# A change to a kernel

A Trainium2 kernel in raw Bass. Each change is traced through the code before it is run; then its result is given, and at the end why.

## The inputs

From the reference program:

~~~python
D_MODEL = 2048
BATCH = 1
SEQ = 256
DEPTH = 1
MIX_WIDTH = D_MODEL
SSM_WIDTH = MIX_WIDTH // 2
SSM_GROUP = 16
SSM_GROUPS = SSM_WIDTH // SSM_GROUP
SSM_STATE = 64
DT_MIN = 1e-3
DT_MAX = 1e-1
QK_NOPE_DIM = 128
QK_ROPE_DIM = 64
V_HEAD_DIM = 128
MLA_WIDTH = MIX_WIDTH - SSM_WIDTH
MLA_HEADS = MLA_WIDTH // V_HEAD_DIM
Q_LORA_RANK = D_MODEL // 4
KV_LORA_RANK = D_MODEL // 8
ROPE_THETA = 10000.0
Q_BLOCK = 128
IN_WIDTH = SSM_WIDTH + Q_LORA_RANK + KV_LORA_RANK + QK_ROPE_DIM
D_FF = ((8 * D_MODEL // 3 + 255) // 256) * 256
CONV_WIDTH = 3
RMS_EPS = 1e-6
_first_inputs = first_inputs
_narrow_inputs = first_inputs
CHUNK = 64
HEAD_DIM = 64
D_SSD = D_MODEL
D_RWKV = D_MODEL
D_MIX = D_SSD + D_RWKV
SSD_HEADS = D_SSD // HEAD_DIM
SSD_GROUPS = 4
SSD_HPG = SSD_HEADS // SSD_GROUPS
SSD_STATE = 128
CONV_WIDTH_2 = 4
D_XBC = D_SSD + 2 * SSD_GROUPS * SSD_STATE
RWKV_HEADS = D_RWKV // HEAD_DIM
DECAY_LORA = 96
AAA_LORA = 96
GATE_LORA = 256
GATED_NORM_EPS = 1e-5
def setup_inputs(seed=0):
    out = dict(first_inputs(seed))
    for name, value in second_inputs(seed + 1).items():
        if name != "x":
            out[name + "_2"] = value
    return out
def setup_inputs(seed=0):
    import zlib
    import numpy as np
    out = dict(_drawn_inputs(seed))
    spreads = {}
    factors = {}
    for name, (base, spread) in spreads.items():
        noise = np.random.default_rng([zlib.crc32(name.encode()), seed]).standard_normal(out[name].shape)
        drawn = base * np.exp(spread * noise) if base else spread * noise
        out[name] = __import__('jax').numpy.asarray(drawn.astype(out[name].dtype))
    for name, factor in factors.items():
        out[name] = (out[name] * factor).astype(out[name].dtype)
    return out
~~~

## The kernel

This version passes the check below. Parts that the changes do not touch are left out, as marked.

~~~python
import math
from contextlib import ExitStack
import numpy as np
import concourse.bass as bass
from concourse import mybir
F32 = mybir.dt.float32
F32R = mybir.dt.float32r
I32 = mybir.dt.int32
ALU = mybir.AluOpType
ACT = mybir.ActivationFunctionType
X = mybir.AxisListType.X
MUL, ADD, SUB, MAX, MIN = ALU.mult, ALU.add, ALU.subtract, ALU.max, ALU.min
T = 256
TH = 128
# ... lines 15 to 20 left out
SCRATCH = 1024
BASE = SCRATCH + 128
NTOT = 57040
NARENA = NTOT - RAW * SLOT - 2 * CUT * PIECE
# ... lines 25 to 31 stand in the diff
            ("norm1_g_2", 16), ("dw0", 24), ("dw1", 24), ("dw2", 24), ("dw3", 24),
            ("ssd_conv_b_2", 24), ("ssd_norm_g_2", 16), ("mu_r", 16), ("mu_k", 16), ("mu_v", 16),
            ("mu_wd", 1), ("mu_ad", 1), ("mu_gd", 2), ("rwkv_w0_2", 16), ("rwkv_a0_2", 16),
            ("rwkv_k_k_2", 16), ("rwkv_k_a_2", 16), ("rwkv_r_k_2", 16), ("rwkv_gn_w_2", 16),
# ... lines 36 to 67 left out
    def wait_ge(self, sem, value):
        if value > self.seen.get(sem.name, 0):
            self.seen[sem.name] = value
            self.e.wait_ge(sem, value)
# ... lines 72 to 121 left out
    for _ in g:
        next(g, None)
        yield
def timed(*items):
    n = 0
    for begin, g in items:
        while n < begin:
            n += 1
            yield
        for _ in g:
            n += 1
            yield
AFTER, PAIRS, ROUNDS, STEPS = 24, 56, 20, 100
def second_mixer(main, block, tail, after, *early):
    def heads(e):
        return timed(*((PAIRS + ROUNDS * b + 5 * e, chain(block(2 * b + e, 0), block(2 * b + e, 1))) for b in range(8)))
# ... lines 138 to 144 stand in the diff
    outs = timed(*((OPEN + 6 * c + 9, output(c)) for c in range(8)))
    run(mix((main, 1), (pairs[0], 1), (pairs[1], 1), (ahead, 1), (outs, 1), (setup, 1)))
SHARED = (1, 3, 6, 9, 11, 13)
CLOSING = PAIRS + 8 * ROUNDS + 12
def last_mixer(main, quad, turn, norm, *more):
    quads = [timed(*((8 * j + 4 * p, quad(2 * j + p)) for j in range(4))) for p in range(2)]
    norms = timed(*((36 + 3 * g, norm(g)) for g in range(4)))
    run(mix(*((g, 1) for g in more), (main, 1), (quads[0], 1), (quads[1], 1), (timed((3, turn)), 1), (norms, 1)))
def run(*gens):
    for g in gens:
        for _ in g:
            pass
class Weights:
    def __init__(self, d):
        self.d, self.loads, self.pieces, self.ends, self.tiles = d, [], [], {}, 0
        self.whole, self.cutting, self.place = set(), [], {}
    def load(self, src, n, whole=False):
# ... lines 162 to 176 left out
        self.t0, self.nt, self.k0, self.step, self.wide, self.whole = t0, nt, k0, step, wide, whole
# ... lines 178 to 236 left out
def program(nc, d, out):
    with ExitStack() as ctx:
# ... lines 239 to 251 left out
        top = [0]
        def alloc(*shape, dt=F32):
            n = int(np.prod(shape))
            o = top[0]
            top[0] += (n + 7) // 8 * 8
            assert top[0] <= NARENA, top[0]
            return shaped(at(o, n, dt), shape)
        def within(o, *shape, dt=F32):
            return shaped(at(o, int(np.prod(shape)), dt), shape)
# ... lines 261 to 277 left out
        s5_pe, s5_v, s5_a, s5_g = (signal(f"s5_{e}") for e in ("pe", "dve", "act", "pool"))
# ... lines 279 to 302 left out
        def C(name, a=0, b=None):
            o, n = CST_AT[name]
            return cst[:, o + a:o + (n if b is None else b)]
# ... lines 306 to 311 left out
        ident, ones, blk = C("ident"), C("ones"), C("blk")
# ... lines 313 to 317 left out
        base = top[0]
        hno = top[0]
# ... lines 320 to 326 left out
        s5 = {n: alloc(32) for n in ("dt", "mag", "phi", "kf", "r", "sn", "cs", "sh", "ar", "ai", "den",
                                     "zr", "zi", "t1", "t2", "are", "mag2")}
        Cz = [alloc(32, 32) for _ in range(2)]
        Bw = [alloc(8, 128) for _ in range(2)]
        xsq = within(top[0], 16, T)
        Bw1 = [alloc(8, 128) for _ in range(2)]
        Cz1 = [alloc(32, 32) for _ in range(2)]
        K0 = alloc(8, 128)
        tabs = [[alloc(NB, TH) for _ in range(2)] for _ in range(2)]
# ... lines 336 to 346 stand in the diff
        cqn = within(hno2, 4, T)
        ckn = within(hno2 + 2048, 2, T)
        kz = within(hno2 + 3072, 2, T)
        pt2 = [(within(hno2 + 512 * n, T), within(hno2 + 512 * n + T, T)) for n in range(4)]
        y = u
        wzo = top[0]
        wz = [tuple(alloc(2, 2, TH) for _ in range(3)) for _ in range(2)]
        aB = [within(wzo, 32, 32), within(wzo + 1024, 32, 32)]
        t1_, t2_ = within(wzo + 2048, 32, 16), within(wzo + 2560, 32, 16)
        qn, kn = hn[:, 0:8, :], hn[:, 8:16, :]
        qpo = top[0]
        qp = alloc(4, T)
        Bc = [within(qpo, 32, 16), within(qpo + 512, 32, 16)]
        o = h[:, 8:16, :]
        vt = h[:, 0:8, :].rearrange("p (a b) c -> p a (b c)", a=2)
        pos = within(qpo, T)
        pf_ = within(qpo + T, 2 * T)
# ... lines 364 to 371 left out
        top[0] = ffo + 2 * 22 * T
        cvs = [alloc(2, T) for _ in range(4)]
        sums = [alloc(T) for _ in range(4)]
        top[0] = ffo + 2 * 22 * T
# ... lines 376 to 379 left out
        top[0] = ffo
# ... lines 381 to 412 left out
        m3, bm, s32 = C("m3"), C("bm"), C("s32")
# ... lines 414 to 425 left out
        top[0] = mark
        z = alloc(16, T)
        assert top[0] <= bufo + 2 * 2560
        top[0] = bufo + 3 * 2560
# ... lines 430 to 509 left out
        def square_of(N, i):
            if N in N_ssd:
                return (*sqb, spare, rl)[i]
            return xsq[:, i, :] if N is N_attn else (xb3 if N is N_two else sqb)[(N.q0 + i) % 2]
        def total_of(N):
            return sqb if N is N_mla else (spare, xb3[2])
# ... lines 516 to 519 left out
        def weight_of(N, i):
            return w12[:, i:i + 1] if N is N_two else W(N.weight[0], N.weight[1] + i)
# ... lines 522 to 524 left out
            return raw[:, r * SLOT + o:r * SLOT + o + n], (ld_raw[r], 16 * (i // RAW + 1))
        def hi_of(j):
            return cut[weights.place[j] % CUT][:, 0:weights.pieces[j][2]]
        def lo_of(j):
# ... lines 529 to 535 stand in the diff
            e = math.floor(math.log2(rest))
            q_ = math.floor(rest / 2.0 ** (e - bits + 1)) * 2.0 ** (e - bits + 1)
            PC.append(q_)
            rest -= q_
        PC.append(float(np.float32(rest)))
        scale = float((128 + 64) ** -0.5)
        def tensor_program(pe):
            def linear(L, rhs, ready, *begin, free=(), done=None):
                for w in begin:
                    pe.wait_ge(*w)
                for what, t, kc, at_ in L.walk():
# ... lines 547 to 552 left out
                    elif what == "tile" and n >= len(L.banks):
# ... lines 554 to 593 left out
            def add_total(N):
                pe.wait_ge(*(mla_g if N is N_mla else glu_g)["sum", 7])
                pe.matmul(banks[N.bank][:, 0:T], ones, total_of(N)[0], start=True, stop=True).then_inc(
                    *sum_pe((N.id,)))
            def add_sums(*Ns):
                for N in Ns:
                    pe.wait_ge(*norm_g["add", N.q0 + 15])
                    pe.matmul(banks[N.bank][:, 0:T], ones, SUMMED[N.id], start=True, stop=True).then_inc(
# ... lines 602 to 645 left out
            def s5_pair(c, p):
# ... lines 647 to 800 left out
            def solve(b):
                for e in range(2):
                    pe.wait_ge(*wkv_v["prep", 2 * b + e])
                for j in range(4):
                    hf, i = j // 2, 2 * b + j % 2
                    for e in range(2):
                        R = HALVES[e]
# ... lines 808 to 941 left out
            def turn_dt():
                R = slice(96, 128)
# ... lines 944 to 1044 left out
        def vector_program(v):
# ... lines 1046 to 1091 left out
            def low(N):
# ... lines 1093 to 1106 left out
            def both_rates(*ready):
# ... lines 1108 to 1120 left out
                v.reciprocal(ms, rl).then_inc(*norm_v(("rm",)))
                yield
                v.wait_ge(*norm_v["rm"])
# ... lines 1124 to 1165 left out
            def sincos(sig, ang, kf, r, cs, sh, act, name):
                v.tensor_scalar(kf, ang, 1.0 / (2 * math.pi), MAGIC, MUL, ADD).then_inc(*sig())
                v.wait_ge(*sig.last)
                v.tensor_scalar(kf, kf, MAGIC, None, SUB).then_inc(*sig())
                v.wait_ge(*sig.last)
                v.scalar_tensor_tensor(out=r, in0=kf, scalar=-PC[0], in1=ang, op0=MUL, op1=ADD).then_inc(*sig())
                for c in PC[1:]:
                    v.wait_ge(*sig.last)
                    v.scalar_tensor_tensor(out=r, in0=kf, scalar=-c, in1=r, op0=MUL, op1=ADD).then_inc(*sig())
                v.wait_ge(*sig.last)
                v.tensor_scalar(r, r, 3.1415925, -3.1415925, MIN, MAX).then_inc(*sig((name, "angle")))
# ... lines 1177 to 1180 left out
                v.tensor_scalar(cs, sh, -2.0, 1.0, MUL, ADD).then_inc(*sig((name, "cos")))
            def s5_first():
                k = s5
                v.wait_ge(*s5_a["dt"])
                v.tensor_tensor(k["t1"], WR("lr"), k["dt"], MUL).then_inc(*s5_v(("lrdt",)))
                v.tensor_tensor(k["phi"], WR("li"), k["dt"], MUL).then_inc(*s5_v(("phi",)))
            def s5_params():
# ... lines 1188 to 1193 stand in the diff
                v.tensor_tensor(k["ai"], k["mag"], k["sn"], MUL).then_inc(*s5_v())
                v.tensor_tensor(k["mag2"], k["mag"], k["mag"], MUL).then_inc(*s5_v(("a",)))
                v.wait_ge(*s5_v.last)
                v.tensor_scalar(k["ar"], k["are"], -1.0, None, ADD).then_inc(*s5_v())
                v.tensor_tensor(k["den"], WR("lr"), WR("lr"), MUL).then_inc(*s5_v())
                v.tensor_tensor(k["t1"], WR("li"), WR("li"), MUL).then_inc(*s5_v())
                v.wait_ge(*s5_v.last)
                v.tensor_tensor(k["den"], k["den"], k["t1"], ADD).then_inc(*s5_v())
# ... lines 1202 to 1205 left out
                v.tensor_tensor(k["t1"], k["ar"], WR("lr"), MUL).then_inc(*s5_v())
                v.tensor_tensor(k["t2"], k["ai"], WR("li"), MUL).then_inc(*s5_v())
                v.wait_ge(*s5_v.last)
                v.tensor_tensor(k["t1"], k["t1"], k["t2"], ADD).then_inc(*s5_v())
                v.wait_ge(*s5_v.last)
                v.tensor_tensor(k["zr"], k["t1"], k["den"], MUL).then_inc(*s5_v())
                v.wait_ge(*s5_v.last)
                v.tensor_tensor(k["t1"], k["ai"], WR("lr"), MUL).then_inc(*s5_v())
                v.tensor_tensor(k["t2"], k["ar"], WR("li"), MUL).then_inc(*s5_v())
                v.wait_ge(*s5_v.last)
                v.tensor_tensor(k["t1"], k["t1"], k["t2"], SUB).then_inc(*s5_v())
                v.wait_ge(*s5_v.last)
                v.tensor_tensor(k["zi"], k["t1"], k["den"], MUL).then_inc(*s5_v())
# ... lines 1219 to 1222 left out
            def s5_ab():
# ... lines 1224 to 1233 left out
                v.tensor_tensor(t1_, t1_, t2_, SUB).then_inc(*s5_v(("ab", 1)))
                v.tensor_tensor(t3, Bc[0], aim, MUL).then_inc(*s5_v())
# ... lines 1236 to 1241 left out
                v.tensor_tensor(t3, t3, t2_, ADD).then_inc(*s5_v(("ab",)))
                v.wait_ge(*s5_v["ab"])
                v.tensor_tensor(t2_, Cc[0], ni, MUL).then_inc(*s5_v())
                v.tensor_tensor(Ch[0], Cc[0], zr, MUL).then_inc(*s5_v())
                yield
                v.tensor_tensor(Ch[1], Cc[1], nr, MUL).then_inc(*s5_v(("c", 1)))
                v.wait_ge(*s5_v["c", 1])
                v.tensor_tensor(Ch[1], Ch[1], t2_, ADD).then_inc(*s5_v(("c", 2)))
                v.wait_ge(*s5_a["ab"])
                v.tensor_tensor(t1_, Cc[1], ni, MUL).then_inc(*s5_v(("c", 3)))
                yield
                v.wait_ge(*s5_v["c", 3])
                v.tensor_tensor(Ch[0], Ch[0], t1_, ADD).then_inc(*s5_v(("cz",)))
                v.wait_ge(*s5_v["cz"])
# ... lines 1256 to 1258 left out
                v.tensor_tensor(t3, Ch[1], are, MUL).then_inc(*s5_v())
                v.wait_ge(*s5_v["c", 4])
                v.tensor_tensor(t1_, t1_, t2_, ADD).then_inc(*s5_v(("c", 5)))
                v.wait_ge(*s5_v["c", 5])
                v.tensor_tensor(t2_, Ch[0], aim, MUL).then_inc(*s5_v(("c", 6)))
# ... lines 1264 to 1283 stand in the diff
                                banks[4][:, 0:256].rearrange("p (c o) -> p c o", c=8).unsqueeze(2).broadcast_to(
# ... lines 1285 to 1337 stand in the diff
                wa, wb, wc = wz[k % 2]
                cb, sb_ = (tabs[c % 2][n][:, 2 * p:2 * p + 2, :].unsqueeze(2).broadcast_to([128, 2, 2, TH])
# ... lines 1340 to 1347 stand in the diff
                v.tensor_tensor(wb, bk, sb_, MUL).then_inc(*s5_v(("bu", k)))
                yield
                v.wait_ge(*s5_g["c1", k])
                for r in range(2):
                    for e in range(2):
                        j = 4 * c + 2 * p + e
                        mg = s5["mag2"][:, j:j + 1].broadcast_to([128, TH])
# ... lines 1355 to 1361 left out
                v.wait_ge(*s5_g["c", k])
                v.tensor_tensor(wa[:, :, 0, :], wb[:, :, 0, :], wc[:, :, 1, :], SUB).then_inc(*s5_v(("st", k)))
                yield
            def s5_output(c):
                v.wait_ge(*s5_pe["y", 2 * c + 1])
                if c:
                    v.wait_ge(*s5_a["y", c - 1])
# ... lines 1369 to 1373 left out
            def angles():
                v.wait_ge(ld_pos, 16)
                v.tensor_copy(pos, posi[:, 0:2 * T:2]).then_inc(*mla_v())
                v.wait_ge(*mla_v.last)
                v.tensor_scalar(pos, pos, C("ifr"), None, MUL).then_inc(*mla_v())
                v.wait_ge(*mla_v.last)
                yield from sincos(mla_v, pos, ak, ar_, csn, ash, mla_a, "rope")
                yield
# ... lines 1382 to 1390 left out
            def head(i):
# ... lines 1392 to 1398 left out
                v.scalar_tensor_tensor(out=sa[:, 0:n], in0=banks[b][:, 0:n], scalar=-scale,
                                       in1=C("zc", 128 - 128 * hf, 256), op0=MUL, op1=SUB).then_inc(*mla_v())
# ... lines 1401 to 1408 left out
            def mla():
# ... lines 1410 to 1415 left out
                def turn_q(t):
                    if t == 0:
                        norm_rate(N_kv)
                    elif t == 2:
                        rope(0, kpe)
                        v.wait_ge(*mla_v.last)
                        for e in range(2):
                            v.tensor_scalar(kz[:, e, :], kpe, C("kp", e, e + 1), None, MUL).then_inc(
# ... lines 1424 to 1486 left out
            def small(t):
                raw_shift(L_sm, t, bank_of(L_sm, t))
                if t == 0:
                    R = slice(96, 128)
# ... lines 1491 to 1497 left out
            def steps_dt():
                R = slice(96, 128)
# ... lines 1500 to 1536 left out
                v.tensor_tensor_scan(cs_[R, :], C("ones", 0, 1)[R, :].broadcast_to([32, T]), p, 0.0, MUL,
                                     ADD).then_inc(*dt_v(("cs",)))
# ... lines 1539 to 1552 left out
                v.tensor_tensor_scan(s3, C("rm"), s1, 0.0, MUL, ADD).then_inc(*wkv_v(("cum", i)))
# ... lines 1554 to 1612 left out
            def block(i, hf):
# ... lines 1614 to 1642 left out
                for e in range(2):
                    R = HALVES[e]
# ... lines 1645 to 1649 left out
                for c in range(4):
                    R, sn = HALVES[0], sbd[2 * e_ + (c + 1) % 2]
# ... lines 1652 to 1737 left out
                    v.tensor_tensor(cbm[:, g, 0:256], b[:, 0:256], C("cm"), MUL).then_inc(*ssd_v())
                    v.tensor_tensor(cbm[:, g, 256:384], b[:, 256:384], C("cm", 0, 128), MUL).then_inc(
                        *ssd_v(("cb", g)))
# ... lines 1741 to 1752 left out
            def quad(q):
                yield
                for i in (2 * q, 2 * q + 1):
# ... lines 1756 to 1760 left out
                    for e in range(2):
                        hd, x = 2 * i + e, e * T
                        v.tensor_scalar(w[:, e, 0:256], b[:, x:x + T], csT[:, 0, hd:hd + 1], 0.0, SUB, MIN).then_inc(
# ... lines 1764 to 1767 left out
                for i in (2 * q, 2 * q + 1):
# ... lines 1769 to 1771 left out
                    v.tensor_tensor(w, w, cbm[:, i // 4, :].unsqueeze(1).broadcast_to([128, 2, 384]), MUL).then_inc(
# ... lines 1773 to 1785 left out
            def halves_of_y():
                for n in range(2):
                    for i in range(8 * n, 8 * n + 8, 2):
                        v.wait_ge(*ssd_a["vv", i])
                        v.tensor_tensor(vvr[:, 1, i, :], yl[:, i, :], vvr[:, 0, i, :].bitcast(F32), SUB).then_inc(
# ... lines 1791 to 1809 left out
            def setup():
                yield from s5_params()
                ab = s5_ab()
                next(ab)
                factors()
                yield
# ... lines 1816 to 1827 stand in the diff
            for i in range(16):
                v.wait_ge(ld_x[i // 4], 16)
                low(N_attn)(i)
# ... lines 1831 to 1834 left out
            first_mixer(chain(first_layer(), paired(mla()), flight(head, 16, 4), paired(mla_out())), setup(),
                        s5_pair, s5_tables, s5_output)
# ... lines 1837 to 1839 left out
            gates = Lag(L_glu, glu, low(N_ssm))
            run(linear(L_glu, gates))
            gates.tail()
            out = Lag(L_out2, rated(N_ssm, "ssm", L_out2), lambda t: None, low(N_ffn))
# ... lines 1844 to 1889 left out
        def scalar_program(a):
            cuts = [0]
            def cut_to(j):
                while cuts[0] < min(j, len(weights.pieces)):
# ... lines 1894 to 1901 left out
                    a.activation(hi_of(k), src, ACT.Copy).then_inc(*hi_a(("hi", k)))
# ... lines 1903 to 1910 left out
            def square(N, i, *ready):
# ... lines 1912 to 1924 left out
                a.activation(square_of(N, i), N.chunks[i], ACT.Square).then_inc(*norm_a(("sq", q)))
            def high(N, i):
                a.activation(N.outs[i][0], N.chunks[i], ACT.Copy, scale=weight_of(N, i)).then_inc(
# ... lines 1928 to 1938 left out
            def norm_highs(N):
                for i in range(N.nk):
                    if isinstance(N.outs[i], tuple):
                        a.wait_ge(*norm_v["x", N.x0 + i])
                        a.activation(N.outs[i][0], xb3[(N.x0 + i) % 3], ACT.Copy).then_inc(*norm_a(("hi", N.x0 + i)))
            def copy_out(dst, bank, L, t, *name):
                a.wait_ge(*lin_pe["tile", L.number(t)])
                a.activation(dst, banks[bank][:, 0:T], ACT.Copy).then_inc(*ev_a(name))
            def s5_params():
                k = s5
                a.activation(k["dt"], WR("ldt"), ACT.Exp).then_inc(*s5_a(("dt",)))
                a.wait_ge(*s5_v["lrdt"])
                a.activation(k["mag"], k["t1"], ACT.Exp).then_inc(*s5_a(("mag",)))
            def first_squares():
                k = s5
                for n in range(5):
                    if n == 1:
                        a.wait_ge(*s5_v["phi", "angle"])
                        a.activation(k["sn"], k["r"], ACT.Sin).then_inc(*s5_a())
                        a.activation(k["sh"], k["r"], ACT.Sin, scale=0.5).then_inc(*s5_a(("phi", "half")))
                    else:
                        for i in range(4 * max(n - 1, 0), 4 * max(n - 1, 0) + 4):
                            a.activation(xsq[:, i, :], h[:, i, :], ACT.Square).then_inc(
                                *norm_a(("sq", N_attn.q0 + i)))
                    yield
            def weighted_x():
                for i in range(16):
                    a.wait_ge(*norm_a["sq", N_attn.q0 + i])
                    a.wait_ge(*norm_v["lo", N_attn.x0 + i])
                    a.activation(h[:, i, :], h[:, i, :], ACT.Copy, scale=W("attn_norm_w", i)).then_inc(
                        *norm_a(("xw", i)))
                    if i % 6 == 5:
                        yield
                yield
            def blocks(pairs, name):
                for dst, src in pairs:
                    for e, R in enumerate(HALVES):
                        a.activation(dst[R, :, 16 * e:16 * e + 16], src[R, :, :], ACT.Copy).then_inc(
                            *s5_a(*([(name,)] if dst is pairs[-1][0] and e else [])))
            def s5_ab():
                a.wait_ge(*s5_g["zero", 0])
# ... lines 1980 to 1982 left out
            def s5_transposed():
                for r in range(2):
                    for n in range(2):
                        a.wait_ge(*s5_pe["abT", r, n])
                        a.activation(Bw1[r][:, 4 * n:4 * n + 4, :].rearrange("p a b -> p (a b)"),
                                     banks[4 + 2 * r + n][:, :], ACT.Copy).then_inc(*s5_a(("abT", r, n)))
                yield
            def s5_cz():
                a.wait_ge(*s5_v["cz"])
                blocks(((Cz[0], Ch[0]), (Cz[1], Ch[1])), "cz")
                yield
            def s5_ca():
                a.wait_ge(*s5_g["zero", 1])
                a.wait_ge(*s5_v["ca"])
                blocks(((Cz1[0], t1_), (Cz1[1], t3)), "ca")
                yield
            def s5_output(c):
                a.wait_ge(*s5_v["s", c])
# ... lines 2001 to 2026 stand in the diff
                yield
                yield
                yield
                a.wait_ge(*mla_v["rope", "angle"])
                a.activation(ssn, ar_, ACT.Sin).then_inc(*mla_a())
                a.activation(ash, ar_, ACT.Sin, scale=0.5).then_inc(*mla_a(("rope", "half")))
                yield
            def head(i):
# ... lines 2035 to 2039 left out
                a.activation(sa[:, 0:n], sa[:, 0:n], ACT.Exp, bias=s4[:, 0:1], scale=-1.0,
# ... lines 2041 to 2045 left out
                a.activation(dg4[i % 4], ident, ACT.Copy, scale=s4[:, 3:4]).then_inc(*mla_a(("dg", i)))
# ... lines 2047 to 2051 left out
                a.activation(sb_[:, 0:n], banks[b][:, 0:n], ACT.Copy).then_inc(*mla_a(("pT", i)))
                yield
                a.wait_ge(*mla_pe["o", i])
                a.activation(o[:, hd, hf * 128:(hf + 1) * 128], banks[b][:, 0:128], ACT.Copy).then_inc(
                    *mla_a(("o", i)))
            def mla():
# ... lines 2058 to 2071 left out
                for hf in range(2):
                    for n in range(2):
                        a.wait_ge(*lin_pe["uv", hf, n])
                        a.activation(vt[:, hf, n * 512:(n + 1) * 512], banks[n][:, :], ACT.Copy).then_inc(
                            *ev_a(("v", hf, n)))
                    yield
            def mla_out():
# ... lines 2079 to 2088 left out
                def cut_y(t):
                    if t < 14 and t % 2:
                        a.wait_ge(*s5_a["y", t // 2])
                        a.activation(hnr[:, 0, t // 2, :], y[:, t // 2, :], ACT.Copy).then_inc(*glu_a(("yhi", t // 2)))
                yield from linear(L_out, cut_y)
            def squaring(L, *key):
                Ns, key = key[0], key[1:]
                def chunk(t):
                    for N in Ns:
                        square(N, t, res_v[(*key, t)])
                    if Ns[0] is N_last and t in SHARED:
                        a.wait_ge(*norm_a.last)
                        a.activation(h[:, t, :], h[:, t, :], ACT.Copy, scale=W("norm_f_g_2", t)).then_inc(
# ... lines 2102 to 2110 left out
            def conv(t):
# ... lines 2112 to 2117 left out
                a.activation(s, sums[t % 4], ACT.Identity, bias=W("ffn_conv_b", j + 44 * val),
                             scale=W("cw2", j + 44 * val)).then_inc(*ffn_a(("id", t)))
# ... lines 2120 to 2175 left out
            def steps_dt():
                R = slice(96, 128)
# ... lines 2178 to 2191 left out
            def prep(i):
# ... lines 2193 to 2205 left out
                a.activation(pb[:, :, 1:33], s3.rearrange("p (a b) -> p a b", b=32), ACT.Exp,
                             scale=-math.exp(-0.5)).then_inc(*wkv_a())
# ... lines 2208 to 2223 left out
            def block(i, hf):
# ... lines 2225 to 2247 left out
                for c in range(4):
                    R, sn = HALVES[1], sbd[2 * e_ + (c + 1) % 2]
# ... lines 2250 to 2272 left out
            def convolved(L, dst):
                def weighted(t):
# ... lines 2275 to 2279 left out
                    a.activation(cvb[t % 2], shp[t % 2], ACT.Identity, bias=W("ssd_conv_b_2", t),
                                 scale=W("dw3", t)).then_inc(*ssd_a(("id", t)))
# ... lines 2282 to 2329 left out
            def halves_of_y():
                a.wait_ge(ld_y, 16)
                for n in range(2):
                    a.wait_ge(*lin_pe["piece", L_z.place[15, 8 * n + 7][0]])
                    for i in range(8 * n, 8 * n + 8):
                        a.activation(vvr[:, 0, i, :], yl[:, i, :], ACT.Copy).then_inc(*ssd_a(("vv", i)))
# ... lines 2336 to 2356 left out
                high(N_attn, i)
                if i == 7:
                    cut_to(1)
# ... lines 2360 to 2367 stand in the diff
            a.activation(hnr[:, 0, 7, :], y[:, 7, :], ACT.Copy).then_inc(*glu_a(("yhi", 7)))
            def glu(t):
                a.wait_ge(*lin_pe["tile", L_glu.number(t)])
                if t >= 2:
                    a.wait_ge(*glu_v["y2", t - 2])
                a.activation(sqb[t % 2], banks[t % 4][:, 0:T], ACT.Sigmoid, bias=W("ssm_b_glu", t)).then_inc(
# ... lines 2374 to 2427 left out
            a.activation(rl, banks[5][:, 0:T], ACT.Copy).then_inc(*last_a(("rate",)))
        def pool_program(g):
            def linear(L, done=None):
                for what, t, kc, at_ in L.walk():
                    if what == "done" and done:
                        done(t)
                    elif what == "step":
                        yield
            def norm(N):
                for i in range(N.nk):
                    if isinstance(N.outs[i], tuple) and N.on_pool(i):
                        x = N.x0 + i
# ... lines 2440 to 2464 stand in the diff
                sb_ = tabs[c % 2][1][:, 2 * p:2 * p + 2, :].unsqueeze(2).broadcast_to([128, 2, 2, TH])
                yield
                g.wait_ge(*s5_v["bu", k])
                g.tensor_tensor(wc[:, :, 0, :], wa[:, :, 0, :], wb[:, :, 1, :], ADD).then_inc(*s5_g())
                g.tensor_tensor(wc[:, :, 1, :], wa[:, :, 1, :], wb[:, :, 0, :], SUB).then_inc(*s5_g(("c1", k)))
# ... lines 2470 to 2476 stand in the diff
                g.wait_ge(*s5_g["c", k])
                g.tensor_tensor(wa[:, :, 1, :], wb[:, :, 1, :], wc[:, :, 0, :], ADD).then_inc(*s5_g(("st", k)))
                yield
# ... lines 2480 to 2509 left out
            def cut_y(t):
                if t < 14 and t % 2:
                    g.wait_ge(*glu_a["yhi", t // 2])
                    g.tensor_tensor(hnr[:, 1, t // 2, :], y[:, t // 2, :], hnr[:, 0, t // 2, :].bitcast(F32),
                                    SUB).then_inc(*glu_g(("ylo", t // 2)))
# ... lines 2515 to 2517 left out
            def conv(t):
                if t % 2:
# ... lines 2520 to 2526 left out
                    g.tensor_tensor(far[:, 1, j % 22, :], s[:, 1, :], far[:, 0, j % 22, :].bitcast(F32), SUB).then_inc(*ffn_g(("lo", j)))
            def gate_up(t):
                if t % 2:
                    j = t // 2
                    g.wait_ge(*ffn_a["hi2", j])
                    g.tensor_tensor(far[:, 1, j % 22, :], cvs2[j % 4], far[:, 0, j % 22, :].bitcast(F32), SUB).then_inc(*ffn_g(("lo2", j)))
            def small(t):
                if t > 1:
                    g.wait_ge(*wkv_a["gd", t - 2])
                    g.tensor_tensor(gdr[:, 1, t - 2, :], scr[5], gdr[:, 0, t - 2, :].bitcast(F32), SUB).then_inc(
                        *wkv_g(("gd", t - 2)))
            def solve(b):
# ... lines 2539 to 2545 left out
                for r in range(31):
# ... lines 2547 to 2549 left out
                    g.tensor_tensor(prod, XB[:, r + 1:32, r:r + 1].broadcast_to([128, n, r + 1]),
                                    XX[:, r:r + 1, 0:r + 1].broadcast_to([128, n, r + 1]), MUL).then_inc(*wkv_g())
# ... lines 2552 to 2556 left out
            def main():
                yield from linear(L_sm, small)
                for b in range(8):
                    if b == 0:
                        g.wait_ge(*norm_v["lo", N_two.x0 + 15])
                        for q in (XA, *gt, *bkx, *sbd):
                            g.memset(q, 0.0).then_inc(*wkv_g(*([("zero",)] if q is sbd[-1] else [])))
# ... lines 2564 to 2578 left out
            def after(b):
                yield from flight(lambda i: iter(range(7)), 2, 2)
                yield
                yield from solve(b)
            for q in (*Cz, *aB):
                g.memset(q, 0.0).then_inc(*s5_g(*([("zero", 0)] if q is aB[1] else [])))
            g.wait_ge(*norm_pe["sq", N_attn.q0 + 15])
# ... lines 2586 to 2592 stand in the diff
            def glu(t):
                g.wait_ge(*glu_v["y2", t])
                sum_squares(glu_g, N_ssm, t)
            run(linear(L_glu, glu))
# ... lines 2597 to 2602 left out
            for i in range(1, 16, 2):
                g.wait_ge(*ssd_a["vv", i])
                g.tensor_tensor(vvr[:, 1, i, :], yl[:, i, :], vvr[:, 0, i, :].bitcast(F32), SUB).then_inc(
# ... lines 2606 to 2616 left out
        def sync_program(s):
# ... lines 2618 to 2639 left out
            for r in range(2):
                s.dma_start(Cc[r], d[("cre", "cim")[r]]).then_inc(ld_c[r], 16)
# ... lines 2642 to 2677 left out
def constants():
    c = np.zeros((128, NCST), np.float32)
    def put(name, v):
        o, n = CST_AT[name]
        c[:, o:o + n] = v
# ... lines 2683 to 2692 left out
    put("perm", perm)
# ... lines 2694 to 2696 left out
    put("m3", np.concatenate([incl, strict, incl], 1))
    put("s32", (p[:, None] % 32) < np.arange(32)[None])
    put("bm", same)
    put("bm4", p[:, None] // 32 == np.arange(4)[None])
    zc = np.zeros((128, 256), np.float32)
    zc[:, 128:] = np.where(p[None] <= p[:, None], 0.0, np.finfo(np.float32).min)
    put("zc", zc)
    cm = np.ones((128, 256))
    cm[:, 0:128] = p[:, None] <= p[None]
    put("cm", cm)
    put("kp", np.stack([p < 64, p >= 64], 1))
# ... lines 2708 to 2713 stand in the diff
    return np.ascontiguousarray(w.reshape(K // 128, 128, N // M, M).transpose(2, 1, 0, 3)).reshape(
        N // M, 128, K // 128 * M)
def layout(x):
# ... lines 2717 to 2723 left out
    def put(name, v):
        o, n = VEC_AT[name]
        vec[:, o:o + n] = v
# ... lines 2727 to 2817 left out
~~~

## The check

Each version is built for the chip and then run in the instruction-level simulator with its race detector on. The run must end, and the outputs must be finite and agree with the reference within bounds. A version can fail by a data race, a semaphore race, a deadlock, NaN or inf, wrong values, a read of memory that it has not written, or a refusal by the build. The simulator fills memory that was never written with NaN and refuses most reads of bytes that still belong to an earlier tile.

## Change 1, to the kernel above

~~~diff
--- before.py
+++ after.py
@@ -25,7 +25,10 @@
 HALVES = (slice(0, 64), slice(64, 128))
 NB = 4
 CST_COLS = [("ident", 128), ("ones", 128), ("blk", 128), ("perm", 128), ("m3", 384), ("s32", 32),
-            ("bm", 128), ("bm4", 4), ("zc", 256), ("cm", 256), ("kp", 2), ("ifr", 1), ("rm", 256)]
+            ("bm", 128), ("bm4", 4), ("zc", 256), ("cm", 256), ("kp", 2), ("ifr", 1), ("rm", 256),
+            ("ramp", 128), ("magic", 1)]
+MAGIC = 12582912.0
+TURN = 6.283185
 VEC_COLS = [("attn_norm_w", 16), ("mla_q_norm_w", 4), ("mla_kv_norm_w", 2), ("ssm_out_norm_w", 8),
             ("mla_out_norm_w", 8), ("ffn_norm_w", 16), ("cw0", 88), ("cw1", 88), ("cw2", 88),
             ("ffn_conv_b", 88), ("final_norm_w", 16), ("ssm_d", 8), ("ssm_b_glu", 8),
@@ -138,7 +141,7 @@
     tails = timed(*((PAIRS + ROUNDS * (i // 2 + 1) + 5 * (i % 2), tail(i)) for i in range(16)))
     afters = timed(*((AFTER + ROUNDS * b, after(b)) for b in range(8)))
     run(mix((main, 5), (heads(0), 1), (heads(1), 1), (tails, 1), (afters, 1), *((g, 1) for g in early)))
-OPEN = 17
+OPEN = 14
 def first_mixer(main, setup, pair, tables, output):
     pairs = [timed(*((OPEN + 6 * c + 3 * p, pair(c, p)) for c in range(8))) for p in range(2)]
     ahead = timed(*((OPEN + 6 * c + 1, tables(c + 1)) for c in range(7)))
@@ -336,11 +339,8 @@
         o_ = top[0]
         bT = [cq.rearrange("p a (b c) -> p (a b) c", c=32), within(o_ - 1024, 32, 32)]
         Ch = [within(o_ - 2048, 32, 16), within(o_ - 1536, 32, 16)]
-        pwc, pws = alloc(8, 32), alloc(8, 32)
-        t3 = within(top[0], 32, 16)
-        tmpA, tmpB = alloc(NB, 64), alloc(NB, 64)
-        low_cs, low_sn = alloc(32, 16), alloc(32, 16)
-        Cc = [low_cs, low_sn]
+        t3 = alloc(32, 16)
+        Cc = [alloc(32, 16) for _ in range(2)]
         dg4 = [alloc(128) for _ in range(4)]
         hn = within(hno, 16, T)
         hno2 = hno + 4096
@@ -529,7 +529,6 @@
             return cut[weights.place[j] % CUT][:, PIECE:PIECE + weights.pieces[j][2]]
         def nrhs(kc):
             return hnr[:, :, kc, :]
-        MAGIC = 12582912.0
         PC = []
         rest = 2 * math.pi
         for bits in (8, 8, 10):
@@ -1188,6 +1187,7 @@
                 k = s5
                 v.wait_ge(*s5_v["phi"])
                 yield from sincos(s5_v, k["phi"], k["kf"], k["r"], k["cs"], k["sh"], s5_a, "phi")
+                s5_turns()
                 v.wait_ge(*s5_v.last)
                 v.wait_ge(*s5_a["mag"])
                 v.tensor_tensor(k["are"], k["mag"], k["cs"], MUL).then_inc(*s5_v())
@@ -1264,20 +1264,15 @@
                 yield
                 v.wait_ge(*s5_v["c", 6])
                 v.tensor_tensor(t3, t3, t2_, SUB).then_inc(*s5_v(("ca",)))
-            def s5_powers():
+            def s5_turns():
                 k = s5
-                v.tensor_copy(pwc[:, 0, :], k["cs"]).then_inc(*s5_v())
-                v.tensor_copy(pws[:, 0, :], k["sn"]).then_inc(*s5_v())
-                for n in range(7):
-                    v.wait_ge(*s5_v.last)
-                    v.tensor_tensor(k["t1"], pwc[:, n, :], pwc[:, n, :], MUL).then_inc(*s5_v())
-                    v.tensor_tensor(k["t2"], pws[:, n, :], pws[:, n, :], MUL).then_inc(*s5_v())
-                    v.wait_ge(*s5_v.last)
-                    v.tensor_tensor(pwc[:, n + 1, :], k["t1"], k["t2"], SUB).then_inc(*s5_v())
-                    v.scalar_tensor_tensor(out=pws[:, n + 1, :], in0=pwc[:, n, :], scalar=2.0, in1=pws[:, n, :],
-                                           op0=MUL, op1=MUL).then_inc(*s5_v(("pw", n + 1)))
-                    if n in (2, 6):
-                        yield
+                v.wait_ge(*s5_v["phi", "angle"])
+                v.tensor_scalar(k["kf"], k["r"], 1.0 / math.pi, MAGIC, MUL, ADD).then_inc(*s5_v())
+                v.wait_ge(*s5_v.last)
+                v.tensor_scalar(k["kf"], k["kf"], MAGIC, None, SUB).then_inc(*s5_v())
+                v.wait_ge(*s5_v.last)
+                v.scalar_tensor_tensor(out=k["kf"], in0=k["r"], scalar=1.0 / math.pi, in1=k["kf"], op0=MUL,
+                                       op1=SUB).then_inc(*s5_v(("turns",)))
             def s5_k0():
                 v.wait_ge(*s5_pe["k0"])
                 v.tensor_tensor(K0.rearrange("p c (q o) -> p c q o", q=4),
@@ -1285,53 +1280,12 @@
                                     [128, 8, 4, 32]),
                                 C("bm4").unsqueeze(1).unsqueeze(3).broadcast_to([128, 8, 4, 32]), MUL).then_inc(
                     *s5_v(("k0",)))
-            def s5_low():
-                v.wait_ge(*s5_v["pw", 7])
-                v.wait_ge(*s5_v["c", 3])
-                v.wait_ge(*s5_a["ca"])
-                v.memset(low_cs[:, :, 0:1], 1.0).then_inc(*s5_v())
-                v.memset(low_sn[:, :, 0:1], 0.0).then_inc(*s5_v())
-                for lv in range(4):
-                    n = 1 << lv
-                    ecb = pwc[:, lv + 1, :].unsqueeze(2).broadcast_to([128, 32, n])
-                    esb = pws[:, lv + 1, :].unsqueeze(2).broadcast_to([128, 32, n])
-                    a, b = low_cs[:, :, 0:n], low_sn[:, :, 0:n]
-                    co, si = low_cs[:, :, n:2 * n], low_sn[:, :, n:2 * n]
-                    ta, tb = (q.rearrange("p a b -> p (a b)")[:, 0:32 * n].rearrange("p (g n) -> p g n", g=32)
-                              for q in (tmpA, tmpB))
-                    v.wait_ge(*s5_v.last)
-                    v.tensor_tensor(co, a, ecb, MUL).then_inc(*s5_v())
-                    v.tensor_tensor(ta, b, esb, MUL).then_inc(*s5_v())
-                    v.tensor_tensor(si, b, ecb, MUL).then_inc(*s5_v())
-                    v.tensor_tensor(tb, a, esb, MUL).then_inc(*s5_v())
-                    v.wait_ge(*s5_v.last)
-                    v.tensor_tensor(si, si, tb, ADD).then_inc(*s5_v())
-                    v.tensor_tensor(co, co, ta, SUB).then_inc(*s5_v(*([("low",)] if lv == 3 else [])))
-                    if lv:
-                        yield
             def s5_tables(c):
                 tc, tsn = tabs[c % 2]
-                G = slice(NB * c, NB * c + NB)
-                v.wait_ge(*s5_v["low"])
-                if c >= 2:
-                    v.wait_ge(*s5_g["c", 2 * c - 3])
-                for lv in range(4, 7):
-                    n = 1 << lv
-                    ecb = pwc[:, lv + 1, G].unsqueeze(2).broadcast_to([128, NB, n])
-                    esb = pws[:, lv + 1, G].unsqueeze(2).broadcast_to([128, NB, n])
-                    a, b = (low_cs[:, G, :], low_sn[:, G, :]) if lv == 4 else (tc[:, :, 0:n], None)
-                    co = tc[:, :, n:2 * n]
-                    v.wait_ge(*s5_v.last)
-                    if lv > 4:
-                        v.wait_ge(*s5_a["low", c])
-                    v.tensor_tensor(co, a, ecb, MUL).then_inc(*s5_v())
-                    if lv == 4:
-                        v.tensor_tensor(tmpA[:, :, 0:n], b, esb, MUL).then_inc(*s5_v())
-                    else:
-                        v.wait_ge(*s5_a["ta", c, lv])
-                    v.wait_ge(*s5_v.last)
-                    v.tensor_tensor(co, co, tmpA[:, :, 0:n], SUB).then_inc(*s5_v(("co", c, lv)))
-                    yield
+                v.wait_ge(*s5_a["whole", c])
+                v.scalar_tensor_tensor(out=tc, in0=tsn, scalar=MAGIC, in1=tc, op0=SUB, op1=SUB).then_inc(
+                    *s5_v(("part", c)))
+                yield
             def s5_pair(c, p):
                 k = 2 * c + p
                 bk = b45.rearrange("p (j x) -> p j x", j=2)[:, :, 0:T].rearrange("p j (r t) -> p j r t", r=2)
@@ -1340,8 +1294,7 @@
                            for n in range(2))
                 yield
                 v.wait_ge(*s5_pe["bu", k])
-                v.wait_ge(*s5_v["co", c, 6])
-                v.wait_ge(*s5_g["si", c, 6])
+                v.wait_ge(*s5_a["tab", c])
                 if k >= 2:
                     v.wait_ge(*s5_pe["y", k - 2])
                 v.tensor_tensor(wa, bk, cb, MUL).then_inc(*s5_v())
@@ -1816,12 +1769,11 @@
                 yield from rate(N_attn)
                 next(ab)
                 yield from ab
-                yield from s5_powers()
                 s5_k0()
-                yield from s5_low()
+                yield
                 yield from s5_tables(0)
-                yield
-                yield
+                for _ in range(8):
+                    yield
                 yield from angles()
             v.wait_ge(ld_vec, 16)
             s5_first()
@@ -2001,26 +1953,30 @@
                 a.activation(y[:, c, :], spare, ACT.Gelu_apprx_tanh).then_inc(*s5_a(("y", c)))
                 yield
             def s5_tables(c):
-                a.wait_ge(*s5_v["low"])
-                if c == 1:
+                tc, tsn = tabs[c % 2]
+                a.wait_ge(*s5_v["turns"])
+                if c == 0:
+                    a.wait_ge(*s5_v["ca"])
+                    a.wait_ge(*s5_a["cz"])
+                elif c == 1:
                     a.wait_ge(*s5_v["k0"])
-                if c >= 2:
+                else:
                     a.wait_ge(*s5_v["b", 2 * c - 3])
                     a.wait_ge(*s5_g["c", 2 * c - 3])
-                for q, low_ in zip(tabs[c % 2], (low_cs, low_sn)):
-                    a.activation(q[:, :, 0:16], low_[:, NB * c:NB * c + NB, :], ACT.Copy).then_inc(
-                        *s5_a(*([("low", c)] if low_ is low_sn else [])))
-                yield
-                for lv in (5, 6):
-                    n = 1 << lv
-                    a.wait_ge(*s5_v["co", c, lv - 1])
-                    a.wait_ge(*s5_g["si", c, lv - 1])
-                    a.wait_ge(*s5_a["low", c])
-                    for e in range(NB):
-                        a.activation(tmpA[:, e, 0:n], tabs[c % 2][1][:, e, 0:n], ACT.Copy,
-                                     scale=pws[:, lv + 1, NB * c + e:NB * c + e + 1]).then_inc(
-                            *s5_a(*([("ta", c, lv)] if e == NB - 1 else [])))
-                    yield
+                for e in range(NB):
+                    a.activation(tc[:, e, :], C("ramp"), ACT.Copy,
+                                 scale=s5["kf"][:, NB * c + e:NB * c + e + 1]).then_inc(*s5_a())
+                a.wait_ge(*s5_a.last)
+                a.activation(tsn, tc, ACT.Identity, bias=C("magic")).then_inc(*s5_a(("whole", c)))
+                yield
+                a.wait_ge(*s5_v["part", c])
+                a.activation(tsn, tc, ACT.Sin, scale=-TURN).then_inc(*s5_a())
+                a.activation(tc, tc, ACT.Sin, scale=TURN / 2).then_inc(*s5_a())
+                a.wait_ge(*s5_a.last)
+                a.activation(tc, tc, ACT.Square).then_inc(*s5_a())
+                a.wait_ge(*s5_a.last)
+                a.activation(tc, tc, ACT.Identity, scale=-2.0, bias=ones[:, 0:1]).then_inc(*s5_a(("tab", c)))
+                yield
             def angles():
                 a.wait_ge(*s5_v["ab"])
                 a.dma_start(posi, d["pos"].partition_broadcast(128)).then_inc(ld_pos, 16)
@@ -2360,8 +2316,8 @@
             cut_to(CUT - 1)
             a.wait_ge(ld_cst, 16)
             setup = timed((0, first_squares()), (5, rate(N_attn)), (7, s5_ab()), (9, s5_transposed()), (10, s5_cz()),
-                          (11, s5_ca()), (12, weighted_x()), (15, s5_tables(0)),
-                          (18, angles()))
+                          (11, s5_ca()), (12, s5_tables(0)), (14, weighted_x()),
+                          (17, angles()))
             first_mixer(chain(linear(L_in, lambda t: None), paired(mla()), flight(head, 16, 4), paired(mla_out())),
                         setup, lambda c, p: iter(range(6)), s5_tables, s5_output)
             a.wait_ge(*s5_a["y", 7])
@@ -2440,25 +2396,6 @@
                         g.wait_ge(*norm_a["hi", x])
                         g.tensor_tensor(N.outs[i][1], xb3[x % 3], N.outs[i][0].bitcast(F32), SUB).then_inc(
                             *norm_g(("lo", x)))
-            def s5_tables(c):
-                tc, tsn = tabs[c % 2]
-                G = slice(NB * c, NB * c + NB)
-                g.wait_ge(*(s5_v["b", 2 * c - 3] if c >= 2 else s5_v["k0"] if c else s5_v["low"]))
-                for lv in range(4, 7):
-                    n = 1 << lv
-                    ecb = pwc[:, lv + 1, G].unsqueeze(2).broadcast_to([128, NB, n])
-                    esb = pws[:, lv + 1, G].unsqueeze(2).broadcast_to([128, NB, n])
-                    a, b = (low_cs[:, G, :], low_sn[:, G, :]) if lv == 4 else (tc[:, :, 0:n], tsn[:, :, 0:n])
-                    si = tsn[:, :, n:2 * n]
-                    if lv > 4:
-                        g.wait_ge(*s5_a["low", c])
-                        g.wait_ge(*s5_v["co", c, lv - 1])
-                    g.wait_ge(*s5_g.last)
-                    g.tensor_tensor(si, b, ecb, MUL).then_inc(*s5_g())
-                    g.tensor_tensor(tmpB[:, :, 0:n], a, esb, MUL).then_inc(*s5_g())
-                    g.wait_ge(*s5_g.last)
-                    g.tensor_tensor(si, si, tmpB[:, :, 0:n], ADD).then_inc(*s5_g(("si", c, lv)))
-                    yield
             def s5_pair(c, p):
                 k = 2 * c + p
                 wa, wb, wc = wz[k % 2]
@@ -2470,7 +2407,7 @@
                 yield
                 yield
                 g.wait_ge(*s5_v["sc", k])
-                g.wait_ge(*s5_g["si", c, 6])
+                g.wait_ge(*s5_a["tab", c])
                 g.tensor_tensor(wc, wa, sb_, MUL).then_inc(*s5_g(("c", k)))
                 yield
                 g.wait_ge(*s5_v["b", k])
@@ -2586,7 +2523,7 @@
             for q in Cz1:
                 g.memset(q, 0.0).then_inc(*s5_g(*([("zero", 1)] if q is Cz1[1] else [])))
             first_mixer(chain(linear(L_in), paired(mla()), flight(head, 16, 4), paired(mla_out())),
-                        timed((15, s5_tables(0))), s5_pair, s5_tables, lambda c: iter(range(1)))
+                        iter(()), s5_pair, lambda c: iter(range(2)), lambda c: iter(range(1)))
             g.wait_ge(*glu_a["yhi", 7])
             g.tensor_tensor(hnr[:, 1, 7, :], y[:, 7, :], hnr[:, 0, 7, :].bitcast(F32), SUB).then_inc(
                 *glu_g(("ylo", 7)))
@@ -2708,6 +2645,8 @@
     fr = np.float32(10000.0) ** (-np.arange(0, 64, 2, dtype=np.float32) / np.float32(64))
     put("ifr", fr.astype(np.float32)[p % 32][:, None])
     put("rm", (np.arange(256) % 32 != 0)[None])
+    put("ramp", (np.arange(128) - 64)[None])
+    put("magic", MAGIC)
     return c
 def tiles(w, M=128):
     K, N = w.shape
~~~

### Trace

1. Hunks in order.
- The constants gain `ramp` (128) and `magic` (1). `MAGIC` becomes a module name, and `TURN` is new.
- `OPEN` goes from 17 to 14.
- `pwc`, `pws`, `tmpA`, `tmpB` and `low_*` go. `t3` and `Cc` get their own allocations.
- Vector: `s5_turns` writes `kf`. The power and low tables go. `s5_tables` becomes one op named `part`. The pair waits on `s5_a["tab", c]`. Setup yields change.
- Scalar: `s5_tables` builds `tc` and `tsn`, and the setup ticks move.
- Pool: its tables go, and its pair waits on `tab`.
- `constants` fills `ramp` and `magic`.

2. Are the values the same? The old tables used `pwc[:, lv + 1]`, so column t held angle 2·phi·t. The new `kf` is r/π minus its rounding, which is 2·phi in turns within ±0.5. Column t holds `kf`·(t-64), at most 32 turns in size. `tsn` is that plus 12582912, which rounds it to an integer. `part` is (tsn - MAGIC) - tc, the negated fraction. `Sin` with scale -6.283185 gives the sine, and 1 - 2·sin² of half the angle gives the cosine. The arguments stay below π. The shift by 64 is a constant phase, applied by the same tables before and after a scan that starts the range, so it should cancel. The fp32 error near 32 turns is about 1e-5 rad. The values hold.

3. Memory. `tabs` is 4 × 512 floats ending at `o_`, so `Ch[0]` and `Ch[1]` are exactly `tabs[0]`, and `bT[1]` is `tabs[1]`. Does Scalar overwrite `Ch` early? For c = 0 it waits on `s5_v["ca"]`, after every Vector use of `Ch`, and on `s5_a["cz"]`, its own copy. For c = 1 it waits on `k0`, as the old table writers did. For c ≥ 2 it waits on Vector `b` and Pool `c` of pair 2c-3, the last printed readers of that slot. The cross-engine accesses close.

4. Allocation. The old block was 256+256+256+256+512+512 = 2048 floats. The new one is 512+512+512 = 1536. `Cc` no longer shares bytes with `t3`. The constants grow by 129 columns. Where `cst` stands is left out, so the total cannot be formed.

5. `kf` before its first use: `turns` follows `("phi", "angle")`, with a wait between each dependent op, and Scalar waits on `turns`. `sincos` reads `kf` only before `angle`. The Scalar `Sin` ops only read `r`. No later printed writer of `kf` exists. `ramp`, `magic` and `ones` arrive under `ld_cst`, which Scalar waits on before the mixer. The [128,1] bias and scale operands are legal for an ACTIVATE.

6. Does Vector meet a pair before its table? Let X be the setup step that emits `s5_k0`. In the old code the powers took steps X and X+1, `s5_low` took X+2 to X+4, and the table levels X+5 to X+7. The pair started at 17 and waited on `co` at 18, before setup in that step, so the passing version implies X+7 ≤ 17 and X ≤ 10. Now `part` 0 is emitted at X+1 ≤ 11. Scalar emits `whole` 0 at 12 and `tab` 0 at 13. The Vector pair waits at 15. No cycle appears.

7. Scalar `angles` starts at 17 and waits on `("rope", "angle")` at 20. Scalar `tables(2)` comes at 21, as does Vector `tables(2)`, which waits on `whole` 2. Does Vector emit the rope angle first? The new setup spends one yield, one in `tables(0)` and eight more, so `angles` falls at X+10 ≤ 20, one step before 21. It closes narrowly. `tables(1)` at 15 and its second half at 16 meet `part` 1 from Vector step 15.

8. `weighted_x` now follows `tables(0)`, so `xw` depends on `part` 0 and through it on `s5_pe["k0"]`. The PE waits on `xw`, and the PE step of `k0`, are left out. Whether the first u tile is ready at step 14 is also left out. No verdict can rest there.

9. Same-engine order inside the second half of Scalar `s5_tables`:
`a.activation(tsn, tc, ACT.Sin, scale=-TURN).then_inc(*s5_a())`
`a.activation(tc, tc, ACT.Sin, scale=TURN / 2).then_inc(*s5_a())`
The first reads all 512 columns of `tc` (4 × 128). The second overwrites the same 512. Is there a wait between? `a.wait_ge(*s5_a.last)` stands only after the second. The wait on `("part", c)` precedes both. With s5_a at n before the pair, nothing asks for n+1 before the overwrite starts.

10. Does FIFO issue close it? The Trainium skill's page on ScalarE says that back-to-back ACTIVATEs overlap by about 93 ns, and its PSUM page calls the queue strict FIFO. That orders starts, not the completion of a read against a later write. The kernel itself treats this write-after-read as needing a semaphore. `weighted_x` waits on Scalar's own `norm_a["sq", ...]` before rewriting `h[:, i, :]`, whose earlier Scalar accesses are all reads, the square's among them. The `SHARED` branch does `a.wait_ge(*norm_a.last)` before rewriting `h[:, t, :]`. Vector waits between the op that reads `t1` for `zr` and the next write of `t1`, though that write needs nothing from `zr`. The new pair has no such wait, and it runs for c = 0, 4 and 7 alike.

11. The rest of that half: `Square` and `Identity` on `tc` each follow a wait on `.last`, and `tab` is cumulative, so it also covers `tsn`. In the first half the four ramp copies write disjoint slices, and a wait precedes `Identity`. Only the `tsn`/`tc` pair is bare.

12. Weighing: the arithmetic, the aliases and the printed steps hold. The hidden PE schedule is a possible deadlock but unsupported. The unordered read and overwrite of `tc` is present on every schedule, and a detector that needs completion order would meet it at table 0. Some doubt stays, because the hazard is read-then-write on one in-order engine. The forecast is a data race.

Verdict before the run: it fails with a data race (chance of passing: 42 in 100).

### Result

The version passed the check. It also gave the right result on a Trainium2 chip.

## Why change 1 passed

A near version failed with a data race:

~~~text
RaceCondition: Single-core race (core 0)
WRITE(m52_100) without proper synchronization with prior op READ(m57_105) which is Activation instruction #60, but this WRITE is only synchronized with Activation instructions through #59.
Prior Instruction I-28597 : ACT Activation wait:S[s5_dve]>=41 out=[dt.float32@m42_90_set:[[1024, 64], [32, 32], [1, 16]]] in=[dt.float32@m57_105_set:[[512, 64], [1, 512]], 0, 1, 0] func=ActivationFunctionType.Copy  update:S[s5_act]++1
[cut]
~~~

From that version to this one:

~~~diff
--- before.py
+++ after.py
@@ -1188,4 +1188,5 @@
                 v.wait_ge(*s5_v["phi"])
                 yield from sincos(s5_v, k["phi"], k["kf"], k["r"], k["cs"], k["sh"], s5_a, "phi")
+                s5_turns()
                 v.wait_ge(*s5_v.last)
                 v.wait_ge(*s5_a["mag"])
@@ -1769,8 +1770,9 @@
                 next(ab)
                 yield from ab
-                s5_turns()
                 s5_k0()
                 yield
                 yield from s5_tables(0)
+                for _ in range(8):
+                    yield
                 yield from angles()
             v.wait_ge(ld_vec, 16)
@@ -1956,4 +1958,5 @@
                 if c == 0:
                     a.wait_ge(*s5_v["ca"])
+                    a.wait_ge(*s5_a["cz"])
                 elif c == 1:
                     a.wait_ge(*s5_v["k0"])
~~~

The new tables land on bytes that older values used. `Ch = [within(o_ - 2048, 32, 16), within(o_ - 1536, 32, 16)]` covers `tabs[0]`, so the four ramp copies of c = 0 into `tc` overwrite `Ch[0]`, 128 columns each. Scalar still reads `Ch` in `blocks(((Cz[0], Ch[0]), (Cz[1], Ch[1])), "cz")`. `a.wait_ge(*s5_v["ca"])` covers Vector's uses of `Ch`, but not those Scalar reads. `a.wait_ge(*s5_a["cz"])` does.

The near version lacks that wait. The prior op in its message is an ACT Copy. It reads 512 contiguous floats on 64 partitions and writes 16-wide runs at a row step of 32. That is a `blocks` copy into `Cz`. The write is synchronized with Activation only through #59, and this read is #60. The message does not print the writer; it is likely the c = 0 ramp copy. If so, the checker does not accept Scalar program order alone for this pair.

The bare pair of `Sin` ops passed, in the simulator and on the chip. Both read `tc` in the same element order, and the second writes it in place. Why this pair is accepted is stated neither by the message nor by the Trainium skill, so the explanation there stays open.

The other two hunks move `s5_turns` and delay `angles`. Neither makes Scalar wait for its `cz` reads.

The trace in hindsight. Steps 9 and 10 carried the forecast. Step 9 quoted `a.activation(tc, tc, ACT.Sin, scale=TURN / 2)` and found no wait behind the read by the previous `Sin`; that fact is right. Step 10 then took the missing wait for a hazard that needs a semaphore, and the verdict forecast a race from it, though step 12 kept some doubt. It relied on waits elsewhere in the kernel, such as the one on `norm_a["sq", ...]` in `weighted_x`. A wait that is present does not prove that it is required.

The ScalarE page gives an overlap of about 93 ns, and the PSUM page a strict FIFO. Neither says that a later in-place op can overtake an earlier read made in the same order. The printed lines showed that both ops walk `tc` identically, each write trailing the earlier read of that element. That made the hazard doubtful, not certain.

Step 3 did close the real risk: it named the `Ch` overlap with `tabs[0]` and the wait on `s5_a["cz"]`. Step 12 ranked the bare pair above it, as present "on every schedule"; its claim that a detector would meet it at table 0 was false for this checker. Step 4 has a side error: `Cc` never shared bytes with `t3`. The old `t3` lay over `tmpA` and `tmpB`, and `Cc` was `low_cs` and `low_sn`, which come after them.

To carry over. When a change gives old scratch bytes a new writer, list every earlier reader by engine, the writer's own engine included, and find the wait that covers each. A bare same-engine pair whose first op only reads a buffer and whose second walks it in the same order, in place, is not by itself proof of a race.
